# A change to a kernel

A Trainium2 kernel in Tile for eight cores. Each change is traced through the code before it is run; then its result is given, and at the end why.

## The inputs

From the reference program:

~~~python
D_MODEL = 1024
BATCH = 1
SEQ = 512
DEPTH = 2
N_MIXERS = 2
N_POOL_LAYERS = (DEPTH + 1) // 2
N_SSM_LAYERS = DEPTH // 2
RMS_EPS = 1e-5
POOL_WINDOWS = (2, 4, 8, 16)
N_POOL_GROUPS = len(POOL_WINDOWS)
POOL_GROUP = D_MODEL // N_POOL_GROUPS
SSM_EXPAND = 2
D_INNER = SSM_EXPAND * D_MODEL
HEAD_DIM = 64
N_HEADS = D_INNER // HEAD_DIM
N_GROUPS = 4
HEADS_PER_GROUP = N_HEADS // N_GROUPS
D_STATE = 128
CONV_K = 4
CHUNK = 128
CONV_DIM = D_INNER + 2 * N_GROUPS * D_STATE
IN_PROJ_DIM = D_INNER + CONV_DIM + N_HEADS
D_FF = 4 * D_MODEL
kernel_name = "pool_ssd_interleaved_hybrid"
_drawn_inputs = setup_float32
def setup_float32(seed: int = 0) -> dict:
    key = jax.random.key(0)
    ks = jax.random.split(key, 20)
    f32 = jnp.float32
    nrm = lambda k, shape, scale: jax.random.normal(k, shape, f32) * scale
    x = jax.random.normal(ks[0], (BATCH, SEQ, D_MODEL), f32)
    norm_mix_g = 1.0 + nrm(ks[1], (DEPTH, D_MODEL), 0.05)
    norm_mlp_g = 1.0 + nrm(ks[2], (DEPTH, D_MODEL), 0.05)
    pool_w = nrm(ks[3], (N_POOL_LAYERS, N_POOL_GROUPS, POOL_GROUP, POOL_GROUP), POOL_GROUP ** -0.5)
    pool_b = nrm(ks[4], (N_POOL_LAYERS, D_MODEL), 0.02)
    pool_scale = 0.5 + nrm(ks[5], (N_POOL_LAYERS, D_MODEL), 0.05)
    ssm_w_in = nrm(ks[6], (N_SSM_LAYERS, D_MODEL, IN_PROJ_DIM), D_MODEL ** -0.5)
    ssm_conv_w = nrm(ks[7], (N_SSM_LAYERS, CONV_K, CONV_DIM), CONV_K ** -0.5)
    ssm_conv_b = nrm(ks[8], (N_SSM_LAYERS, CONV_DIM), 0.02)
    dt0 = jnp.exp(jax.random.uniform(ks[9], (N_SSM_LAYERS, N_HEADS), f32)
                  * (math.log(0.1) - math.log(0.001)) + math.log(0.001))
    ssm_dt_bias = dt0 + jnp.log(-jnp.expm1(-dt0))
    ssm_a_log = jnp.log(jax.random.uniform(ks[10], (N_SSM_LAYERS, N_HEADS), f32, 1.0, 16.0))
    ssm_d = 1.0 + nrm(ks[11], (N_SSM_LAYERS, N_HEADS), 0.1)
    ssm_norm_g = 1.0 + nrm(ks[12], (N_SSM_LAYERS, D_INNER), 0.05)
    ssm_w_out = nrm(ks[13], (N_SSM_LAYERS, D_INNER, D_MODEL), D_INNER ** -0.5)
    mlp_w1 = nrm(ks[14], (DEPTH, D_MODEL, D_FF), D_MODEL ** -0.5)
    mlp_w2 = nrm(ks[15], (DEPTH, D_FF, D_MODEL), D_FF ** -0.5)
    final_g = 1.0 + nrm(ks[16], (D_MODEL,), 0.05)
    return {"x": x, "norm_mix_g": norm_mix_g, "norm_mlp_g": norm_mlp_g,
            "pool_w": pool_w, "pool_b": pool_b, "pool_scale": pool_scale,
            "ssm_w_in": ssm_w_in, "ssm_conv_w": ssm_conv_w, "ssm_conv_b": ssm_conv_b,
            "ssm_dt_bias": ssm_dt_bias, "ssm_a_log": ssm_a_log, "ssm_d": ssm_d,
            "ssm_norm_g": ssm_norm_g, "ssm_w_out": ssm_w_out,
            "mlp_w1": mlp_w1, "mlp_w2": mlp_w2, "final_g": final_g}
def setup_float32(seed=0):
    import zlib
    import numpy as np
    out = dict(_drawn_inputs(seed))
    spreads = {}
    factors = {'pool_b': 4.522, 'ssm_conv_b': 3.929}
    for name, (base, spread) in spreads.items():
        noise = np.random.default_rng([zlib.crc32(name.encode()), seed]).standard_normal(out[name].shape)
        drawn = base * np.exp(spread * noise) if base else spread * noise
        out[name] = __import__('jax').numpy.asarray(drawn.astype(out[name].dtype))
    for name, factor in factors.items():
        out[name] = (out[name] * factor).astype(out[name].dtype)
    return out
def setup_inputs():
    return {k: jnp.asarray(v).astype(jnp.bfloat16) for k, v in setup_float32(0).items()}
~~~

## The kernel

This version passes the check below. Parts that the changes do not touch are left out, as marked.

~~~python
import numpy as np
import ml_dtypes
import concourse.bass as bass
import concourse.tile as tile
from concourse import mybir
BF = mybir.dt.bfloat16
F32 = mybir.dt.float32
ACT = mybir.ActivationFunctionType
OP = mybir.AluOpType
GROUPS = [list(range(8))]
ALL = ("core_a", "core_b", "hbm")
EPS = 1e-5
SILU_MIN = -44.0
def input_shard_spec():
    return {
        "norm_mlp_g": (None, ALL),
        "final_g": (ALL,),
        "pool_w": (None, ("core_a", "core_b"), None, "hbm"),
        "pool_b": (None, ALL),
        "pool_scale": (None, ALL),
        "ssm_dt_bias": (None, ALL),
        "ssm_a_log": (None, ALL),
# ... lines 23 to 28 left out
TW = 656
# ... lines 30 to 43 left out
def _sel():
    t = np.zeros((8, 512), np.float32)
    for r in range(8):
        t[r, 128 * (r // 2):128 * (r // 2) + 128] = 1.0
    return t.astype(ml_dtypes.bfloat16)
class Buf:
    def __init__(self, pool, tag, shape, dt, bufs, psum=False):
        self.pool, self.tag, self.shape, self.dt, self.bufs = pool, tag, shape, dt, bufs
        self.users = []
        self.tile = None
        self.psum = psum
    @property
    def t(self):
        if self.tile is None:
            self.tile = self.pool.tile(self.shape, self.dt, name=self.tag, tag=self.tag, bufs=self.bufs)
        return self.tile
class SliceOf:
    def __init__(self, b, i):
        self.b, self.i = b, i
    @property
    def t(self):
        return self.b.t[:, self.i, :]
ORDER = []
class Net:
    def __init__(self, t, sem):
        self.t, self.sem = t, sem
        self.tag = "net"
        self.keys = [self]
class Op:
    __slots__ = ("eng", "dur", "fn", "deps", "succ", "bufs", "t0", "prio", "start", "end", "idx", "lab", "names", "lag")
LAT = {"PE": 200, "ACT": 150, "DVE": 130, "POOL": 950, "GP": 110, "SP": 0}
class Plan:
    def __init__(self):
        self.ops = []
        self.last_w = {}
        self.readers = {}
    def add(self, eng, dur, fn, r=(), w=(), t0=0):
        o = Op()
        o.eng, o.dur, o.fn, o.t0 = eng, dur, fn, t0
        o.idx = len(self.ops)
        o.lag = 0
        o.lab = [k.tag if isinstance(k, (Buf, Net)) else (k[0].tag, k[1]) if isinstance(k[0], Buf) else k for k in w]
        deps, bufs = set(), []
        for k in list(r) + list(w):
            b = k[0] if isinstance(k, tuple) else k
            if isinstance(b, Buf) and b not in bufs:
                bufs.append(b)
                b.users.append(o.idx)
        for k in r:
            if k in self.last_w:
                deps.add(self.last_w[k])
            self.readers.setdefault(k, []).append(o.idx)
        for k in w:
            if k in self.last_w:
                deps.add(self.last_w[k])
            deps.update(self.readers.get(k, ()))
            self.last_w[k] = o.idx
            self.readers[k] = []
        deps.discard(o.idx)
        o.deps, o.bufs = sorted(deps), bufs
        self.ops.append(o)
        return o
    def lat(self, a, b):
        if a.eng == b.eng and a.eng == "PE":
            return 0
        return LAT[a.eng] + a.lag
    def priorities(self):
        for o in self.ops:
            o.succ = []
        for o in self.ops:
            for d in o.deps:
                self.ops[d].succ.append(o.idx)
        for o in reversed(self.ops):
            o.prio = o.dur + max([self.lat(o, self.ops[q]) + self.ops[q].prio for q in o.succ], default=0)
# ... lines 118 to 189 left out
    def schedule(self, trials=60):
# ... lines 191 to 193 left out
        best = None
# ... lines 195 to 200 left out
        self.span, self.startt, self.endt = best
        self.order = sorted(range(len(self.ops)), key=lambda i: (self.startt[i], i))
    def follow(self, order):
        self.priorities()
        rank = {i: -k for k, i in enumerate(order)}
        self.span, self.startt, self.endt = self.simulate(rank, 0, order)
        self.order = order
    def fillers(self, fill, tags, warm0):
        spans = {}
        for i, o in enumerate(self.ops):
            for b in o.bufs:
                if b.tag in tags:
                    s = spans.setdefault(b, [self.startt[i], self.endt[i]])
                    s[0], s[1] = min(s[0], self.startt[i]), max(s[1], self.endt[i])
        after, t, prev = {}, warm0, None
        for i in [i for i in self.order if self.ops[i].eng == "PE"]:
            s = self.startt[i]
            if s - t > 220:
                best = None
                for tag, n in tags.items():
                    live = [e for b, (a, e) in spans.items() if b.tag == tag and a < s and e > s - 1]
                    past = sorted(e + 250 for b, (a, e) in spans.items() if b.tag == tag and a < s and e <= s - 1)
                    if len(live) >= n:
                        continue
                    free = n - len(live)
                    lo = max([t] + past[len(past) - free:len(past) - free + 1]) if len(past) >= free else t
                    if best is None or lo < best[0]:
                        best = (lo, tag)
                if best is not None and s - best[0] > 220:
                    n = int((s - best[0] - 100) / (0.512 if prev is not None else 0.9) / 128)
                    after.setdefault(prev, []).append(lambda n=n, tag=best[1]: fill(tag, n))
            t, prev = max(t, self.endt[i]), i
        return after
    def emit(self, after):
        for f in after.get(None, ()):
            f()
        for i in self.order:
            self.ops[i].fn()
            for f in after.get(i, ()):
                f()
def kernel(tc, ins, outs):
# ... lines 242 to 245 left out
    seltab = nc.inline_tensor(_sel(), name="kseltab")
    pid = nc.partition_id()
    grp = pid // 2
    ds = bass.ds
    mm = nc.tensor.matmul
    act = nc.scalar.activation
    vec = nc.vector
    g = nc.gpsimd
    plan = Plan()
    with tc.sbuf_pool(name="const", bufs=1) as cp, tc.sbuf_pool(name="work", bufs=2) as wp, \
            tc.psum_pool(name="psum", bufs=1) as pp:
        x_sb = [cp.tile([128, 2, 1024], BF, name=f"x{i}") for i in range(2)]
        xr = x[0].rearrange("(i j p) d -> i p j d", i=2, j=2, p=128)
        cst = cp.tile([128, TW], BF, name="cst")
        wpool = cp.tile([128, 2, 128], BF, name="wpool")
        scb = cp.tile([128, 128], BF, name="scb")
        pbr = cp.tile([1, 128], BF, name="pbr")
        v0 = cp.tile([128, 4], BF, name="v0")
        with nc.allow_non_contiguous_dma(reason="small vectors"):
            nc.sync.dma_start(x_sb[0][:, 0, :], xr[0, :, 0, :])
            nc.scalar.dma_start(x_sb[0][:, 1, :], xr[0, :, 1, :])
            nc.scalar.preload_act_table_set("natural_log_exp_and_others")
            nc.sync.dma_start(cst[:, 0:400], tab[ds(pid * 128, 128), 0:400])
            nc.sync.dma_start(v0[:, 0:2], ins["norm_mix_g"][0, ds(grp * 256, 256)].rearrange("(r p) -> p r", p=128))
            nc.sync.dma_start(wpool[:], ins["pool_w"][0, 0].rearrange("(c p) o -> p c o", p=128))
            g.dma_start(v0[:, 2:4], ins["norm_mlp_g"][:, :].rearrange("r p -> p r"))
            g.dma_start(scb[:], ins["pool_scale"][0].partition_broadcast(128))
            g.dma_start(pbr[:], ins["pool_b"][:, :])
        NR = 32
        vr = cp.tile([NR, 128], BF, name="vr")
        vec.memset(vr[:], 0.0)
        hv = cp.tile([128, 3, 4], BF, name="hv")
        selt = cp.tile([8, 512], BF, name="selt")
        w1 = [cp.tile([128, 8, 512], BF, name=f"w1_{l}") for l in range(2)]
        w2 = [cp.tile([128, 4, 1024], BF, name=f"w2_{l}") for l in range(2)]
        win = cp.tile([128, 8, 640], BF, name="win")
        wdt = cp.tile([128, 8, 4], BF, name="wdt")
        wo = cp.tile([128, 2, 1024], BF, name="wo")
        def load_w1(l, ks=range(8)):
            for k in ks:
                nc.sync.dma_start(w1[l][:, k, :], ins["mlp_w1"][l, k * 128:(k + 1) * 128, :])
        def load_w2(l, ns=range(2)):
            for n in ns:
                for k in range(4):
                    nc.sync.dma_start(w2[l][:, k, n * 512:(n + 1) * 512],
                                      ins["mlp_w2"][l, k * 128:(k + 1) * 128, n * 512:(n + 1) * 512])
        load_w1(0, range(7))
        def loads_0(payload):
            vec.tensor_copy(w1[0][0:1, 7, 0:1], payload.t[0:1, 0:1])
            load_w1(0, range(7, 8))
# ... lines 296 to 309 left out
        def load_win(c0, off, w):
            for n in range(4):
                ksl = slice(2 * n, 2 * n + 2)
                nc.sync.dma_start(win[:, ksl, c0:c0 + w], wi[:, ksl, ds(off, w)])
        def load_small():
            p = pool_pid[0]
            gq = p // 2
            bc = gq * 128 + (p % 2) * 512
            g.dma_start(vr[6:7, :], ins["norm_mix_g"][1:2, ds(p * 128, 128)])
            g.dma_start(vr[7:8, :], ins["final_g"][:].unsqueeze(0))
            g.dma_start(vr[8:10, :], ins["ssm_norm_g"][0].rearrange("(r p) -> r p", p=128))
            for c in range(2):
                g.dma_start(vr[10 + 4 * c:14 + 4 * c, :], cw[0, :, ds(p * 256 + 128 * c, 128)])
            g.dma_start(vr[18:22, :], cw[0, :, ds(bc + 2048, 128)])
            g.dma_start(vr[26:28, :], cb[0, ds(p * 256, 256)].rearrange("(r p) -> r p", p=128))
            g.dma_start(vr[28:29, :], cb[0:1, ds(bc + 2048, 128)])
            for i, n in enumerate(("ssm_dt_bias", "ssm_a_log", "ssm_d")):
                g.dma_start(hv[:, i, :], ins[n][0].partition_broadcast(128))
        def loads_2(payload):
            vec.tensor_copy(win[0:1, 0, 384:385], payload.t[0:1, 0:1])
            load_win(384, pid * 256, 256)
            for k in range(2):
                for n in range(2):
                    nc.sync.dma_start(wo[:, k, n * 512:(n + 1) * 512],
                                      ins["ssm_w_out"][0, k * 128:(k + 1) * 128, n * 512:(n + 1) * 512])
        ident = cst[:, 272:400]
        tri = cst[:, 400:528]
        slo = cst[:, 528:656]
        ones = cp.tile([128, 128], BF, name="ones")
        vec.memset(ones[:], 1.0)
        epsc = cp.tile([128, 1], F32, name="epsc")
        vec.memset(epsc[:], EPS)
        onec = cp.tile([128, 1], F32, name="onec")
        vec.memset(onec[:], 1.0)
        uin = cp.tile([128, 3, 515], BF, name="uin")
        vec.memset(uin[:, :, 0:3], 0.0)
        vc0 = cp.tile([128, 4], F32, name="vc0")
        stat = cp.tile([128, 8], F32, name="stat")
        rst = cp.tile([128, 4], F32, name="rst")
        blend = cp.tile([128, 4, 144], BF, name="blend")
        vc = cp.tile([128, NR], F32, name="vc")
        abc = cp.tile([128, 4], F32, name="abc")
        dcol = cp.tile([128, 2], F32, name="dcol")
        dd = cp.tile([128, 2, 128], BF, name="dd")
        diag = cp.tile([128, 12, 128], BF, name="diag")
        wo2 = wo
        def B(tag, shape, dt=BF, bufs=2):
            return Buf(wp, tag, shape, dt, bufs)
        def P(tag, bufs=1, dt=F32):
            return Buf(pp, tag, [128, 512], dt, bufs, True)
        def M():
            return P("mm", 4)
        def pe(n, fn, r, w, t0=0):
            return plan.add("PE", n * 0.512, fn, r, w, t0)
        def dve(n, fn, r, w, speed=1, t0=0, k=1):
            return plan.add("DVE", k * 62 + n / (0.96 * speed), fn, r, w, t0)
        def sca(n, fn, r, w, ptr=0, t0=0, k=1):
            return plan.add("ACT", k * (52 + 93 * ptr) + n * 0.84, fn, r, w, t0)
        def gp(n, fn, r, w):
            return plan.add("GP", 60 + n * 2.05, fn, r, w)
        def f2(ap):
            return ap.rearrange("p a f -> p (a f)")
        AG = "R p f -> S p R f"
        ROW = "R p f -> S (R p) f"
        A2A = "R p S f -> S p R f"
        T_AG, T_ROW = 1460, 60
        blocks = [{}]
        old, spare = [], []
        cc, scope = [None], [None]
        def N(name, shape):
            if len(blocks) == 2 and shape == [128, 8, 256]:
                t = old.pop(0)
            elif len(blocks) == 2 and shape == [128, 8, 128]:
                if not spare:
                    t = old.pop(0)
                    spare.extend(f2(t[:])[:, i * 1024:(i + 1) * 1024].rearrange("p (a f) -> p a f", a=8) for i in range(2))
                    b = Net(spare.pop(0), len(blocks[-1]))
                    blocks[-1][b] = t
                else:
                    b = Net(spare.pop(0), len(blocks[-1]))
                    blocks[-1][b] = None
                return b
            else:
                t = cp.tile(shape, BF, name=f"{name}_{len(blocks)}_{len(blocks[-1])}")
            b = Net(t, len(blocks[-1]))
            blocks[-1][b] = t
            return b
        def halves(b):
            n = b.t.shape[-1] // 2
            b.keys = []
            for i in range(2):
                q = Net(b.t[:, :, i * n:(i + 1) * n], b.sem if i == 0 else len(blocks[-1]))
                if i:
                    blocks[-1][q] = None
                b.keys.append(q)
            return b.keys
        def open_block(q):
            if scope[0] is not None:
                scope[0].__exit__(None, None, None)
            scope[0] = tc.collective(replica_groups=GROUPS, shared_outs=[t[:] for t in blocks[q].values() if t is not None], sems=len(blocks[q]))
            cc[0] = scope[0].__enter__()
        def next_block():
            keys = list(blocks[0])
            old.extend(t for t in blocks[0].values() if t is not None and len(t.shape) == 3)
            blocks.append({})
            plan.add("POOL", 300, lambda: open_block(1), [], keys + ["block"])
        def send(dst, src, pattern, dur, keys):
            def fn():
                kw = {"rearrange": pattern} if pattern.startswith("R p S") else {"repeat": pattern}
                sem = cc[0].sems[dst.sem]
                i0 = cc[0].remote_dma_broadcast_einops(dst.t[:], src.t[:], remote_sem=sem, **kw)
                cc[0].wait_inc(sem, i0, acquire=[dst.t[:]])
            o = plan.add("POOL", dur, fn, keys + ["block"], [dst])
            if dur == T_ROW and len(blocks) == 1:
                o.lag = 600
        def rowsum(sq, srcs, n=256):
            sp = P("sm")
            row = B("row", [1, n])
            pe(n * len(srcs) + 100, lambda: [mm(sp.t[:, 0:n], ones[:], q(), start=i == 0, stop=i == len(srcs) - 1)
                                             for i, q in enumerate(srcs)], sq, [sp])
            sca(n, lambda: act(row.t[:], sp.t[0:1, 0:n], ACT.Copy), [sp], [row])
            return row
        def rstd_bc(trow, power, dt, tag, tr=0):
            sp = P("sm")
            t = B("lnt", [128, 256], F32)
            r = B(tag, [128, 256], dt)
            pe(680, lambda: mm(sp.t[:, 0:256], ones[0:8, :], trow.t[:], start=True, stop=True), [trow], [sp], tr)
            sca(256, lambda: act(t.t[:], sp.t[:, 0:256], ACT.Ln, bias=epsc[:], scale=1.0 / 1024), [sp], [t], 1)
            sca(256, lambda: act(r.t[:], t.t[:], ACT.Exp, scale=power), [t], [r])
            return r
# ... lines 440 to 444 left out
        def share(hf, payload, row):
            ag[hf] = N("ag", [128, 8, 256])
            tiny[hf] = N("trow", [8, 256])
            send(ag[hf], payload, AG, T_AG, [payload])
            send(tiny[hf], row, ROW, T_ROW, [row])
        def square(hh):
            hsq = B("hsq", [128, 256])
            sca(256, lambda: act(hsq.t[:], hh.t[:], ACT.Square), [hh], [hsq])
            return hsq
        def pool_consts():
            dve(4, lambda: vec.tensor_copy(vc0[:], v0[:]), [], ["vc0"], 1, 4200)
            dve(128, lambda: vec.tensor_mul(pbr[:], pbr[:], scb[0:1, :]), [], ["pbr"], 2, 4850)
            dve(256, lambda: vec.tensor_tensor(wpool[:], wpool[:], scb[:].unsqueeze(1).to_broadcast([128, 2, 128]), OP.mult),
                [], ["wpool"], 2, 4800)
        pool_pid, pe_pid, row_sent = [], [], [None]
        def pool_stage(hf):
            ag[hf] = N("ag", [128, 8, 256])
            halves(ag[hf])
            hh, hsq = B(f"h{hf}", [128, 256], F32), B("hsq", [128, 256])
            h[hf] = hh
            for c in range(2):
                pool_tokens(hf, c, hh, hsq)
            row = rowsum([(hsq, 0), (hsq, 1)], [lambda: hsq.t[:]])
            tiny[hf] = N("trow", [8, 256])
            send(tiny[hf], row, ROW, T_ROW, [row])
            row_sent[0] = row
        def chans(jj, ic):
            return x_sb[jj // 2][:, jj % 2, ds(pe_pid[0] // 2 * 256 + ic * 128, 128)]
        def pool_tokens(hf, c, hh, hsq):
            jj = 2 * hf + c
            tx = (2900, 3700, 10800, 13200)[jj]
# ... lines 476 to 483 left out
            def rs_():
                act(lt.t[:], stat[:, jj:jj + 1], ACT.Ln, bias=stat[:, 4 + jj:5 + jj])
                act(rst[:, jj:jj + 1], lt.t[:], ACT.Exp, scale=-0.5)
            sca(180, rs_, [("stat", jj), ("stat", 4 + jj)], [lt, ("rst", jj)], 1, 0, 2)
            def bl():
                if jj == 0:
                    vec.tensor_scalar(blend[:, 0, 0:128], cst[:, 0:128], rst[:, 0:1], None, OP.mult)
                else:
                    vec.tensor_scalar(blend[:, jj, :], cst[:, 128:272], rst[:, jj:jj + 1], None, OP.mult)
# ... lines 493 to 501 left out
                def mixf(ic=ic, mix=mix):
                    mm(mix.t[:, 0:128], chans(jj, ic), blend[:, jj, 0:128], start=True, stop=jj == 0)
                    if jj > 0:
                        mm(mix.t[:, 0:16], chans(jj - 1, ic), blend[:, jj - 1, 128:144], start=False, stop=True)
# ... lines 506 to 513 left out
            def resf():
                mm(pps.t[:, 0:128], x_sb[hf][:, c, ds(pe_pid[0] * 128, 128)], ident, start=True, stop=False)
                mm(pps.t[:, 0:128], pbr[:], ones[0:1, :], start=False, stop=False)
            pe(362, resf, ["pbr", "peid"], [pps], max(tg, tx))
            def poolf():
                for ic in range(2):
                    mm(pps.t[:, 0:128], wpool[:, ic, :], mixT.t[:, ic, :], start=False, stop=ic == 1)
# ... lines 521 to 531 left out
            if jj == 3:
                dve(1, lambda: loads_2(payload), [payload, "loads_1"], ["loads_2"])
        def pre_gain(hf, gcol, key):
            hh = h[hf]
            b = hg[hf] = B(f"hg{hf}", [128, 256], F32)
            dve(256, lambda: vec.tensor_scalar(b.t[:], hh.t[:], gcol, None, OP.mult), [hh, (hh, 0), (hh, 1), key], [b], 1.3)
        def update(hf, t, gcol, key):
            payload = B("payload", [128, 256])
            hgb, ho = hg[hf], h[hf]
            hn = h[hf] = B(f"h{hf}", [128, 256], F32)
            dve(256, lambda: vec.scalar_tensor_tensor(payload.t[:], t.t[:, 0:256], gcol, hgb.t[:], OP.mult, OP.add),
                [t, hgb, key], [payload], 0.8)
            dve(256, lambda: vec.tensor_add(hn.t[:], ho.t[:], t.t[:, 0:256]), [ho, (ho, 0), (ho, 1), t], [hn])
            return payload, square(hn)
        def mlp(l, hf, pieces=((0, 256),)):
# ... lines 547 to 550 left out
            for mp in range(2):
# ... lines 552 to 554 left out
                def upf(m, q, ks, first, last, p=p, mp=mp):
                    o = m * 256 + q * 128
                    for k in ks:
                        c0 = (2 * mp + m) * 128
                        mm(p.t[:, o:o + 128], w1[l][:, k, c0:c0 + 128], a.t[:, k, q * 128:(q + 1) * 128],
                           start=first and k == 0, stop=last and k == 7)
                for i, (ks, tw, q, m) in enumerate(parts):
                    one = len(split) == 1
                    first, last = one or i == 0, one or i == 7
                    more = [] if one or i == 0 else [(p, 0, 0)] if i < 7 else [(p, y, z) for y in range(2) for z in range(2)]
                    pe(128 * len(ks), lambda m=m, q=q, ks=ks, f=upf, first=first, last=last: f(m, q, ks, first, last),
                       [a.keys[q], ("w1", l)] + more, [(p, m, q)], tw)
                pk = [(p, m, q) for m in range(2) for q in range(2)]
                for m0, m1 in (((0, 2),), ((0, 1), (1, 2)))[mp] if late else ():
                    n = 256 * (m1 - m0)
                    r = B("relu", [128, n], BF, 4)
                    sca(n, lambda p=p, m0=m0, m1=m1, r=r: act(r.t[:], p.t[:, m0 * 256:m1 * 256], ACT.Relu), pk, [r])
                    dve(n, lambda r=r, q0=2 * mp + m0, q1=2 * mp + m1: vec.tensor_mul(f2(u.t[:, q0:q1, :]), r.t[:], r.t[:]),
                        [r], [(u, 2 * mp + m) for m in range(m0, m1)], 2)
                for m in () if late else range(2):
                    r = B("relu", [128, 256], BF, 4)
                    dve(256, lambda p=p, m=m, r=r: vec.scalar_tensor_tensor(r.t[:], p.t[:, m * 256:(m + 1) * 256], 0.0, r1.t[:],
                                                                            OP.max, OP.mult), pk + [r1], [r], 0.8)
                    sca(256, lambda r=r, q=2 * mp + m: act(u.t[:, q, :], r.t[:], ACT.Square), [r], [(u, 2 * mp + m)])
            uk = [(u, k) for k in range(4)]
            res = []
            for t0, n in pieces:
                src = B("rss" if n == 256 else "rsq", [128, 8, n])
                per = 512 // n
                def part(p, off, c, ks, t0=t0, n=n):
                    for k in ks:
                        mm(p.t[:, off:off + n], w2[l][:, k, c * 128:(c + 1) * 128], u.t[:, k, t0:t0 + n],
                           start=k == 0, stop=k == 3)
                for cp_ in range(8 // per):
                    p = M()
                    cs = range(per * cp_, per * cp_ + per)
                    if cp_ == 0 and n == 256:
                        p2 = M()
                        pe(1536, lambda p=p, p2=p2: [part(p, 0, 0, range(3)), part(p2, 0, 1, range(3))], uk[:3] + [("w2", l)], [p, p2],
                           12400 if l == 0 and hf == 0 else 0)
                        pe(512, lambda p=p, p2=p2: [part(p, 0, 0, [3]), part(p2, 0, 1, [3])], uk[3:], [p, p2])
                        for i, q in enumerate((p, p2)):
                            sca(256, lambda q=q, i=i, src=src: act(src.t[:, i, :], q.t[:, 0:256], ACT.Copy), [q], [(src, i)])
                        continue
                    for c in cs:
                        pe(4 * n, lambda p=p, c=c, part=part, n=n, per=per: part(p, c % per * n, c, range(4)), uk + [("w2", l)], [(p, c % per)],
                           (12400 if c < 4 else 14800) if l == 0 and hf == 0 else 0)
                    pk = [(p, i) for i in range(per)]
                    o = lambda src=src, cs=cs: f2(src.t[:, cs[0]:cs[-1] + 1, :])
                    if n < 256 and cp_ % 2 == 0:
                        dve(512, lambda p=p, o=o: vec.tensor_copy(o(), p.t[:]), pk, [(src, c) for c in cs])
                    else:
                        sca(512, lambda p=p, o=o: act(o(), p.t[:], ACT.Copy), pk, [(src, c) for c in cs])
                dst = N("rsd", [128, 8, 256]) if n == 256 else N("rsq", [128, 8, n])
                send(dst, src, A2A, T_AG * n // 256, [(src, i) for i in range(8)])
                if l == 1 and hf == 1:
                    t = P("tp" if t0 == 0 else "y")
                    def red(t=t, dst=dst, n=n):
                        for k in range(8):
                            mm(t.t[:, 0:n], ident, dst.t[:, k, :], start=k == 0, stop=k == 7)
                    pe(8 * n, red, [dst], [t])
                    res.append(t)
                    continue
                s4, s2, s1 = B("s4", [128, 4, n]), B("s2", [128, 2, n]), B("s1", [128, n])
                dve(4 * n, lambda dst=dst, s4=s4: vec.tensor_add(s4.t[:], dst.t[:, 0:4, :], dst.t[:, 4:8, :]), [dst], [s4], 2)
                dve(2 * n, lambda s2=s2, s4=s4: vec.tensor_add(s2.t[:], s4.t[:, 0:2, :], s4.t[:, 2:4, :]), [s4], [s2], 2)
                dve(n, lambda s1=s1, s2=s2: vec.tensor_add(s1.t[:], s2.t[:, 0, :], s2.t[:, 1, :]), [s2], [s1], 2)
                t = B("st", [128, n])
                dve(n, lambda t=t, s1=s1: vec.tensor_mul(t.t[:], s1.t[:], r1.t[:]), [s1, r1], [t], 2)
                res.append(t)
            return res
        def ssm_consts():
            vps = P("tb", 1, BF)
            pe(64, lambda: nc.tensor.transpose(vps.t[:, 0:NR], vr[:], ident[0:NR, 0:NR]), [], [vps], 21000)
            dve(32, lambda: vec.tensor_copy(vc[:], vps.t[:, 0:NR]), [vps], ["vc"])
            sca(4, lambda: act(abc[:], hv[:, 1, :], ACT.Exp), [], ["abc"], 0, 21000)
            dve(4, lambda: vec.tensor_scalar(abc[:], abc[:], -1.0, None, OP.mult), [], ["abc"])
            def dcs():
                for j in range(2):
                    vec.tensor_copy(dcol[0:64, j:j + 1], hv[0:64, 2, 2 * j:2 * j + 1])
                    vec.tensor_copy(dcol[64:128, j:j + 1], hv[64:128, 2, 2 * j + 1:2 * j + 2])
            dve(4, dcs, [], ["dcol"], 1, 21000, 4)
            dve(256, lambda: [vec.tensor_scalar(dd[:, j, :], ident, dcol[:, j:j + 1], None, OP.mult) for j in range(2)],
                ["dcol"], ["dd"], 1.3, 0, 2)
            for q in range(6):
                dve(256, lambda q=q: [vec.tensor_scalar(diag[:, i, :], ident, vc[:, 10 + i:11 + i], None, OP.mult)
                                      for i in (2 * q, 2 * q + 1)], ["vc"], [("diag", q // 2)], 1.3, 0, 2)
            for k in range(2):
                dve(1024, lambda k=k: vec.tensor_scalar(wo2[:, k, :], wo[:, k, :], vc[:, 8 + k:9 + k], None, OP.mult),
                    ["vc"], [("wo2", k)], 3, 30500)
        def ssm_in(hf):
            d = {}
            a, tr = ag[hf], tiny[hf]
            r1 = rstd_bc(tr, -0.5, F32, "r1")
            dp = M()
            def dtf():
                for j in range(2):
                    for k in range(8):
                        mm(dp.t[:, 4 * j:4 * j + 4], a.t[:, k, j * 128:(j + 1) * 128], wdt[:, k, :], start=k == 0, stop=k == 7)
            def dtr_():
                for j in range(2):
                    mm(dp.t[:, 8 + j:9 + j], tr.t[:, j * 128:(j + 1) * 128], ones[0:8, 0:1], start=True, stop=True)
            pe(740, dtf, [a], [(dp, 0)])
            pe(120, dtr_, [tr], [(dp, 1)])
            rc, dtr = B("rc", [128, 2], F32), B("dtr", [128, 2, 4], F32)
            na, dt = B("na", [128, 2, 4], F32), B("dt", [128, 2, 4], F32)
            adt, ec = B("adt", [128, 2, 4]), B("ec", [128, 2, 4])
            def rcf():
                act(rc.t[:], dp.t[:, 8:10], ACT.Ln, bias=epsc[:], scale=1.0 / 1024)
                act(rc.t[:], rc.t[:], ACT.Exp, scale=-0.5)
            sca(180, rcf, [(dp, 1)], [rc], 1, 0, 2)
            dve(140, lambda: [vec.scalar_tensor_tensor(dtr.t[:, j, :], dp.t[:, 4 * j:4 * j + 4], rc.t[:, j:j + 1],
                                                       hv[:, 0, :], OP.mult, OP.add) for j in range(2)],
                [rc, (dp, 0)], [dtr], 1, 0, 2)
            dve(10, lambda: vec.scalar_tensor_tensor(na.t[:], dtr.t[:], -1.0, dtr.t[:], OP.mult, OP.min), [dtr], [na])
            def naf():
                act(na.t[:], na.t[:], ACT.Exp)
                act(na.t[:], na.t[:], ACT.Ln, bias=onec[:])
            sca(220, naf, [], [na], 1, 0, 2)
# ... lines 674 to 682 left out
                def f(i, j):
                    for k in range(8):
                        mm(p.t[:, i * 256:(i + 1) * 256], win[:, k, j * 128:(j + 1) * 128], a.t[:, k, :], start=k == 0, stop=k == 7)
# ... lines 686 to 709 left out
                def convf(q=q, js=js):
                    for i, j in enumerate(js):
                        for k in range(4):
                            mm(q.t[:, i * 256:(i + 1) * 256], diag[:, 4 * j + k, :],
                               uin[:, j, 256 * hf + k:256 * hf + k + 256], start=k == 0, stop=k == 3)
                pe(1024 * m, convf, [("uin", hf, name), ("uin", 0, name)] + [("diag", j) for j in js], [q])
                cv = B("cv", [128, m, 256])
                def cvf(q=q, js=js, cv=cv):
                    for i, j in enumerate(js):
                        act(cv.t[:, i, :], q.t[:, i * 256:(i + 1) * 256], ACT.Identity, bias=vc[:, 26 + j:27 + j])
# ... lines 720 to 731 left out
            def zvf():
                vec.tensor_tensor(zv.t[:], p.t[:].rearrange("p (a f) -> p a f", a=2), rb(), OP.mult)
# ... lines 734 to 746 left out
            def abf():
                for hd in range(4):
                    mm(ab.t[:, hd * 128:(hd + 1) * 128], lh.t[:, hd, :], tri, start=True, stop=True)
# ... lines 750 to 759 left out
            def tbf():
                for j in range(2):
                    nc.tensor.transpose(tb.t[:, j * 128:(j + 1) * 128], xs.t[:, j, cs], ident)
                if not last:
                    nc.tensor.transpose(tb.t[:, 256:384], bc.t[:, 0, cs], ident)
# ... lines 765 to 770 left out
                def ebf():
                    for hd in range(4):
                        mm(eb.t[:, hd * 128:(hd + 1) * 128], ec.t[:, c, hd:hd + 1].to_broadcast([128, 128]), ident,
                           start=True, stop=True)
# ... lines 775 to 777 left out
                def csf():
                    vec.tensor_tensor(csT.t[:], eb4(), bc.t[:, 1, cs].unsqueeze(1).to_broadcast([128, 4, 128]), OP.mult)
                    vec.tensor_copy(cdec.t[:], eb4()[:, :, 127])
# ... lines 781 to 815 left out
        def ssm_out(hf, c, d):
# ... lines 817 to 824 left out
                def f(p=p, cp_=cp_):
                    for o in range(4):
                        for k in range(2):
                            c0 = (4 * cp_ + o) * 128
                            mm(p.t[:, o * 128:(o + 1) * 128], wo2[:, k, c0:c0 + 128], yz.t[:, k, cs], start=k == 0, stop=k == 1)
# ... lines 830 to 839 left out
            def f():
                for q in range(4):
                    mm(p.t[:, q * 128:(q + 1) * 128], selt[:, q * 128:(q + 1) * 128], trow.t[:], start=True, stop=True)
# ... lines 843 to 849 left out
            def m():
                for q in range(4):
                    mm(total.t[:, 0:128], ident, s4.t[:, q, :], start=q == 0, stop=q == 3)
# ... lines 853 to 859 left out
            send(ag[hf].keys[c], payload, AG, T_AG // 2, [payload])
        def final(hf, t0, n, t):
            m = n // 128
            sl = slice(t0, t0 + n)
            fb, hn, hsq = B("payload", [128, n]), B("hfin", [128, n], F32), B("hsq", [128, n])
            hgb, ho = hg[hf], h[hf]
            dve(n, lambda: vec.scalar_tensor_tensor(fb.t[:], t.t[:, 0:n], fin_g, hgb.t[:, sl], OP.mult, OP.add),
                [t, hgb, "vc"], [fb], 0.8)
            dve(n, lambda: vec.tensor_add(hn.t[:], ho.t[:, sl], t.t[:, 0:n]), [ho, (ho, 0), (ho, 1), t], [hn])
            sca(n, lambda: act(hsq.t[:], hn.t[:], ACT.Square), [hn], [hsq])
            sp, tb = P("sm"), P("tb", 1, BF)
            pay, dst = B("fpay", [128, m, 130], BF, 3), N("fdst", [128, m, 8, 130])
            dve(2, lambda: vec.memset(pay.t[:, :, 128:130], 0.0), [], [(pay, 0)])
            pe(50 * m, lambda: [mm(sp.t[:, j:j + 1], hsq.t[:, j * 128:(j + 1) * 128], ones[:, 0:1], start=True, stop=True)
                                for j in range(m)], [hsq], [sp])
            pe(n, lambda: [nc.tensor.transpose(tb.t[:, j * 128:(j + 1) * 128], fb.t[:, j * 128:(j + 1) * 128], ident)
                           for j in range(m)], [fb], [tb])
            sca(2, lambda: act(pay.t[:, :, 128], sp.t[:, 0:m], ACT.Copy), [sp], [(pay, 0)])
            dve(n, lambda: vec.tensor_copy(pay.t[:, :, 0:128], tb.t[:, 0:n].rearrange("p (a f) -> p a f", a=m)),
                [tb], [(pay, 1)], 2)
            send(dst, pay, "R p t f -> S p t R f", T_AG * n // 256, [(pay, 0), (pay, 1)])
            fs = B("fs", [128, m], F32)
            dve(20, lambda: vec.tensor_reduce(fs.t[:], dst.t[:, :, :, 128], mybir.AxisListType.X, OP.add), [dst], [fs])
            def fsf():
                act(fs.t[:], fs.t[:], ACT.Ln, bias=epsc[:], scale=1.0 / 1024)
                act(fs.t[:], fs.t[:], ACT.Exp, scale=-0.5)
            sca(180, fsf, [], [fs], 1, 0, 2)
            for j in range(m):
                o = Net(x_sb[hf][:, t0 // 128 + j, :].rearrange("p (a f) -> p a f", a=8), 0)
                dve(1024, lambda j=j, o=o: vec.tensor_scalar(o.t[:], dst.t[:, j, :, 0:128], fs.t[:, j:j + 1], None, OP.mult),
                    [dst, fs], [o], 3)
                r0 = hf * 256 + t0 + j * 128
                plan.add("SP", 600, lambda o=o, r0=r0: nc.sync.dma_start(out[0, r0:r0 + 128, :], f2(o.t[:])), [o], [("out", hf, r0)])
        mix_g1, fin_g, mlp_g1 = vc[:, 6:7], vc[:, 7:8], vc0[:, 3:4]
        plan.add("PE", 10, lambda: pe_pid.append(nc.tensor.partition_id()), [], ["peid"], 2500)
        pool_consts()
        pool_stage(0)
        plan.add("GP", 1100, lambda: pool_pid.append(g.partition_id()), [row_sent[0]], ["poolid"])
        plan.add("GP", 4800, load_small, [], ["poolid"])
        pool_stage(1)
        ssm_consts()
        d = [None, None]
        for hf in range(2):
            pre_gain(hf, mix_g1, "vc")
            payload, hsq = update(hf, mlp(0, hf)[0], mix_g1, "vc")
            share(hf, payload, rowsum([hsq], [lambda hsq=hsq: hsq.t[:]]))
        for hf in range(2):
            d[hf] = ssm_in(hf)
        next_block()
        def late_loads():
            g.tensor_copy(w1[1][0:8, :, 0:1], tiny_in[1].t[:, 0:8].unsqueeze(2))
            g.tensor_copy(w2[1][0:8, :, 0:1024:512], tiny_in[1].t[:, 0:8].rearrange("p (a b) -> p a b", b=2))
            load_w1(1)
            load_w2(1)
        tiny_in = list(tiny)
        plan.add("SP", 15000, late_loads, [tiny_in[1]], [("w1", 1), ("w2", 1)])
        for hf in range(2):
            pre_gain(hf, mlp_g1, "vc0")
            ag[hf] = N("ag", [128, 8, 256])
            halves(ag[hf])
            d[hf]["h"], h[hf], d[hf]["hsq"] = h[hf], B(f"h{hf}", [128, 256], F32), B("hsq", [128, 256])
            for c in range(2):
                scan(hf, c, d[hf])
                ssm_out(hf, c, d[hf])
            hsq = d[hf]["hsq"]
            row = rowsum([(hsq, 0), (hsq, 1)], [lambda hsq=hsq: hsq.t[:]])
            tiny[hf] = N("trow", [8, 256])
            send(tiny[hf], row, ROW, T_ROW, [row])
        for hf in range(2):
            pre_gain(hf, fin_g, "vc")
            pieces = ((0, 256),) if hf == 0 else ((0, 128), (128, 128))
            for (t0, n), t in zip(pieces, mlp(1, hf, pieces)):
                final(hf, t0, n, t)
        def fill(tag, n):
            p = P(tag, 4 if tag == "mm" else 1)
            for c in range(0, n, 4):
                w = 128 * min(4, n - c)
                mm(p.t[:, 0:w], ones[:], ones[:, 0:1].to_broadcast([128, w]), start=True, stop=True)
        if ORDER:
            plan.follow(ORDER)
        else:
            plan.schedule()
        eng = mybir.EngineType
        with tc.manual_schedule(engines={eng.PE, eng.DVE, eng.Activation, eng.Pool, eng.SP}):
            open_block(0)
            plan.emit(plan.fillers(fill, {"y": 1, "tp": 1, "sm": 1, "mm": 4}, 500))
            scope[0].__exit__(None, None, None)
~~~

## The check

Each version is built for the chip and then run in the instruction-level simulator with its race detector on. The run must end, and the outputs must be finite and agree with the reference within bounds. A version can fail by a data race, a semaphore race, a deadlock, NaN or inf, wrong values, a read of memory that it has not written, or a refusal by the build. The simulator fills memory that was never written with NaN and refuses most reads of bytes that still belong to an earlier tile. Tile gives a tile its slot at its first write; tiles of one tag take their slots in the order in which the code first writes them, while other ready work may be reordered; a deadlock over slots is found when the kernel is built. The race detector takes semaphore waits and drains, with what follows from them, as order. Queue order serves between TensorE's matmuls and transposes, except in the row-tile case below; on another engine it does not order a compute instruction's write after an earlier compute instruction's read, whatever the distance. It also counts as data races, when nothing orders them, two engines on one PSUM bank and 32-partition quadrant, reads included; two matmuls from different row tiles of one tiling mode into one bank and quadrant; and two Pool instructions in which different Q7 cores both read or both write the same 16 partitions, the cores being counted from each operand's start partition. A wait on an engine's compute instruction covers its earlier compute instructions. Most reads of SBUF or PSUM bytes last written under another tensor's name are refused, padding included.

## Change 1, to the kernel above

~~~diff
--- before.py
+++ after.py
@@ -63,7 +63,33 @@
     @property
     def t(self):
         return self.b.t[:, self.i, :]
-ORDER = []
+ORDER = [
+    450, 0, 4, 5, 6, 21, 20, 1, 7, 8, 11, 9, 22, 3, 2, 12, 10, 13, 23, 28, 24, 14, 26, 25, 15, 27, 17, 18, 19, 16,
+    29, 30, 31, 33, 34, 32, 35, 36, 101, 37, 38, 91, 92, 104, 39, 93, 94, 95, 96, 97, 40, 41, 98, 103, 102, 99,
+    105, 42, 107, 106, 100, 108, 88, 43, 109, 48, 111, 44, 110, 46, 89, 112, 113, 47, 45, 55, 90, 54, 118, 117,
+    56, 120, 57, 119, 49, 114, 50, 58, 62, 115, 53, 121, 59, 51, 60, 52, 72, 123, 122, 61, 73, 63, 116, 84, 124,
+    82, 65, 66, 78, 69, 142, 125, 64, 79, 67, 70, 148, 76, 74, 138, 149, 80, 126, 75, 83, 143, 87, 68, 144, 77,
+    81, 71, 145, 150, 146, 127, 151, 147, 139, 152, 128, 154, 153, 140, 129, 156, 155, 130, 141, 131, 167, 132,
+    136, 163, 133, 267, 166, 134, 164, 168, 135, 157, 86, 165, 161, 137, 85, 158, 160, 159, 215, 162, 169, 181,
+    216, 182, 183, 184, 217, 194, 170, 218, 206, 171, 219, 195, 172, 220, 205, 173, 174, 221, 175, 179, 185, 196,
+    207, 176, 222, 186, 177, 340, 208, 197, 187, 178, 198, 188, 199, 180, 189, 236, 200, 190, 191, 209, 268, 223,
+    201, 248, 210, 224, 202, 301, 211, 203, 247, 225, 212, 237, 238, 213, 249, 192, 227, 257, 239, 214, 204, 228,
+    240, 241, 271, 274, 193, 250, 272, 242, 275, 243, 277, 244, 304, 226, 251, 305, 245, 269, 229, 307, 258, 270,
+    230, 308, 231, 252, 278, 273, 312, 302, 232, 253, 259, 276, 303, 246, 279, 233, 309, 260, 254, 280, 234, 341,
+    265, 281, 344, 235, 261, 310, 287, 255, 313, 385, 345, 306, 266, 349, 288, 377, 380, 256, 342, 311, 262, 381,
+    350, 315, 343, 314, 347, 282, 285, 317, 263, 346, 323, 352, 316, 264, 348, 283, 378, 324, 284, 351, 379, 289,
+    353, 318, 386, 383, 355, 319, 354, 321, 382, 320, 325, 357, 291, 356, 322, 361, 358, 292, 384, 326, 359, 327,
+    286, 360, 387, 293, 365, 362, 290, 328, 363, 388, 367, 329, 330, 392, 389, 364, 331, 390, 294, 368, 394, 366,
+    295, 332, 391, 393, 395, 396, 296, 369, 334, 397, 298, 335, 297, 398, 299, 411, 337, 300, 370, 399, 333, 371,
+    336, 338, 401, 400, 372, 339, 373, 402, 376, 374, 403, 375, 412, 405, 404, 462, 407, 413, 463, 406, 414, 517,
+    408, 516, 418, 409, 410, 468, 476, 423, 415, 475, 477, 416, 470, 421, 422, 417, 469, 419, 424, 420, 464, 427,
+    478, 425, 428, 465, 467, 426, 466, 437, 479, 439, 481, 480, 440, 473, 482, 471, 434, 474, 441, 433, 472, 429,
+    435, 430, 500, 502, 432, 501, 499, 431, 436, 503, 486, 438, 506, 483, 495, 507, 442, 510, 494, 505, 497, 512,
+    508, 496, 484, 509, 513, 511, 498, 485, 514, 489, 504, 487, 491, 515, 538, 490, 443, 527, 528, 488, 529, 444,
+    492, 540, 445, 531, 493, 446, 539, 541, 448, 542, 447, 449, 530, 543, 451, 544, 452, 532, 453, 518, 454, 533,
+    519, 455, 520, 545, 521, 546, 534, 535, 547, 522, 536, 548, 537, 456, 457, 523, 460, 524, 458, 461, 525, 459,
+    526,
+]
 class Net:
     def __init__(self, t, sem):
         self.t, self.sem = t, sem
@@ -227,7 +253,7 @@
                     if best is None or lo < best[0]:
                         best = (lo, tag)
                 if best is not None and s - best[0] > 220:
-                    n = int((s - best[0] - 100) / (0.512 if prev is not None else 0.9) / 128)
+                    n = int((s - best[0] - 100) / (0.512 if s > 8000 else 0.9) / 128)
                     after.setdefault(prev, []).append(lambda n=n, tag=best[1]: fill(tag, n))
             t, prev = max(t, self.endt[i]), i
         return after
@@ -254,6 +280,8 @@
     plan = Plan()
     with tc.sbuf_pool(name="const", bufs=1) as cp, tc.sbuf_pool(name="work", bufs=2) as wp, \
             tc.psum_pool(name="psum", bufs=1) as pp:
+        ones = cp.tile([128, 128], BF, name="ones")
+        vec.memset(ones[:], 1.0)
         x_sb = [cp.tile([128, 2, 1024], BF, name=f"x{i}") for i in range(2)]
         xr = x[0].rearrange("(i j p) d -> i p j d", i=2, j=2, p=128)
         cst = cp.tile([128, TW], BF, name="cst")
@@ -335,8 +363,6 @@
         ident = cst[:, 272:400]
         tri = cst[:, 400:528]
         slo = cst[:, 528:656]
-        ones = cp.tile([128, 128], BF, name="ones")
-        vec.memset(ones[:], 1.0)
         epsc = cp.tile([128, 1], F32, name="epsc")
         vec.memset(epsc[:], EPS)
         onec = cp.tile([128, 1], F32, name="onec")
@@ -348,6 +374,8 @@
         rst = cp.tile([128, 4], F32, name="rst")
         blend = cp.tile([128, 4, 144], BF, name="blend")
         vc = cp.tile([128, NR], F32, name="vc")
+        dg = cp.tile([128, 128], BF, name="dg")
+        last_out = cp.tile([64, 1024], BF, name="last_out")
         abc = cp.tile([128, 4], F32, name="abc")
         dcol = cp.tile([128, 2], F32, name="dcol")
         dd = cp.tile([128, 2, 128], BF, name="dd")
@@ -376,7 +404,7 @@
         blocks = [{}]
         old, spare = [], []
         cc, scope = [None], [None]
-        def N(name, shape):
+        def N(name, shape, dt=BF):
             if len(blocks) == 2 and shape == [128, 8, 256]:
                 t = old.pop(0)
             elif len(blocks) == 2 and shape == [128, 8, 128]:
@@ -390,7 +418,7 @@
                     blocks[-1][b] = None
                 return b
             else:
-                t = cp.tile(shape, BF, name=f"{name}_{len(blocks)}_{len(blocks[-1])}")
+                t = cp.tile(shape, dt, name=f"{name}_{len(blocks)}_{len(blocks[-1])}")
             b = Net(t, len(blocks[-1]))
             blocks[-1][b] = t
             return b
@@ -579,8 +607,8 @@
             uk = [(u, k) for k in range(4)]
             res = []
             for t0, n in pieces:
-                src = B("rss" if n == 256 else "rsq", [128, 8, n])
-                per = 512 // n
+                src = B("rss" if n == 256 else "rsq" if n == 128 else "rse", [128, 8, n])
+                per = min(512 // n, 4)
                 def part(p, off, c, ks, t0=t0, n=n):
                     for k in ks:
                         mm(p.t[:, off:off + n], w2[l][:, k, c * 128:(c + 1) * 128], u.t[:, k, t0:t0 + n],
@@ -602,18 +630,13 @@
                     pk = [(p, i) for i in range(per)]
                     o = lambda src=src, cs=cs: f2(src.t[:, cs[0]:cs[-1] + 1, :])
                     if n < 256 and cp_ % 2 == 0:
-                        dve(512, lambda p=p, o=o: vec.tensor_copy(o(), p.t[:]), pk, [(src, c) for c in cs])
+                        dve(n * per, lambda p=p, o=o, w=n * per: vec.tensor_copy(o(), p.t[:, 0:w]), pk, [(src, c) for c in cs])
                     else:
-                        sca(512, lambda p=p, o=o: act(o(), p.t[:], ACT.Copy), pk, [(src, c) for c in cs])
+                        sca(n * per, lambda p=p, o=o, w=n * per: act(o(), p.t[:, 0:w], ACT.Copy), pk, [(src, c) for c in cs])
                 dst = N("rsd", [128, 8, 256]) if n == 256 else N("rsq", [128, 8, n])
                 send(dst, src, A2A, T_AG * n // 256, [(src, i) for i in range(8)])
                 if l == 1 and hf == 1:
-                    t = P("tp" if t0 == 0 else "y")
-                    def red(t=t, dst=dst, n=n):
-                        for k in range(8):
-                            mm(t.t[:, 0:n], ident, dst.t[:, k, :], start=k == 0, stop=k == 7)
-                    pe(8 * n, red, [dst], [t])
-                    res.append(t)
+                    res.append(dst)
                     continue
                 s4, s2, s1 = B("s4", [128, 4, n]), B("s2", [128, 2, n]), B("s1", [128, n])
                 dve(4 * n, lambda dst=dst, s4=s4: vec.tensor_add(s4.t[:], dst.t[:, 0:4, :], dst.t[:, 4:8, :]), [dst], [s4], 2)
@@ -625,23 +648,24 @@
             return res
         def ssm_consts():
             vps = P("tb", 1, BF)
-            pe(64, lambda: nc.tensor.transpose(vps.t[:, 0:NR], vr[:], ident[0:NR, 0:NR]), [], [vps], 21000)
+            pe(64, lambda: nc.tensor.transpose(vps.t[:, 0:NR], vr[:], ident[0:NR, 0:NR]), [], [vps], 16400)
             dve(32, lambda: vec.tensor_copy(vc[:], vps.t[:, 0:NR]), [vps], ["vc"])
-            sca(4, lambda: act(abc[:], hv[:, 1, :], ACT.Exp), [], ["abc"], 0, 21000)
+            sca(4, lambda: act(abc[:], hv[:, 1, :], ACT.Exp), [], ["abc"], 0, 18600)
             dve(4, lambda: vec.tensor_scalar(abc[:], abc[:], -1.0, None, OP.mult), [], ["abc"])
             def dcs():
                 for j in range(2):
                     vec.tensor_copy(dcol[0:64, j:j + 1], hv[0:64, 2, 2 * j:2 * j + 1])
                     vec.tensor_copy(dcol[64:128, j:j + 1], hv[64:128, 2, 2 * j + 1:2 * j + 2])
-            dve(4, dcs, [], ["dcol"], 1, 21000, 4)
+            dve(4, dcs, [], ["dcol"], 1, 18600, 4)
             dve(256, lambda: [vec.tensor_scalar(dd[:, j, :], ident, dcol[:, j:j + 1], None, OP.mult) for j in range(2)],
                 ["dcol"], ["dd"], 1.3, 0, 2)
             for q in range(6):
                 dve(256, lambda q=q: [vec.tensor_scalar(diag[:, i, :], ident, vc[:, 10 + i:11 + i], None, OP.mult)
                                       for i in (2 * q, 2 * q + 1)], ["vc"], [("diag", q // 2)], 1.3, 0, 2)
+            dve(128, lambda: vec.tensor_scalar(dg[:], ident, fin_g, None, OP.mult), ["vc"], ["dg"], 1.3)
             for k in range(2):
                 dve(1024, lambda k=k: vec.tensor_scalar(wo2[:, k, :], wo[:, k, :], vc[:, 8 + k:9 + k], None, OP.mult),
-                    ["vc"], [("wo2", k)], 3, 30500)
+                    ["vc"], [("wo2", k)], 3, 26500)
         def ssm_in(hf):
             d = {}
             a, tr = ag[hf], tiny[hf]
@@ -890,8 +914,46 @@
                     [dst, fs], [o], 3)
                 r0 = hf * 256 + t0 + j * 128
                 plan.add("SP", 600, lambda o=o, r0=r0: nc.sync.dma_start(out[0, r0:r0 + 128, :], f2(o.t[:])), [o], [("out", hf, r0)])
+        def last_terms(hf):
+            hi, lo = B("hhi", [128, 256], BF, 1), B("hlo", [128, 256], BF, 1)
+            hk = [h[hf], (h[hf], 0), (h[hf], 1)]
+            sca(256, lambda hh=h[hf]: act(hi.t[:], hh.t[:], ACT.Copy), hk, [hi])
+            dve(256, lambda hh=h[hf]: vec.tensor_sub(lo.t[:], hh.t[:], hi.t[:]), hk + [hi], [lo])
+            return hi, lo
+        def final_t(hf, t0, n, dst, hi, lo, i):
+            tags = ((P("tp"), P("y")), (M(), M()), (M(), M()))[i]
+            mats = (lambda: ident, lambda: dg[:])
+            for q in range(2):
+                def early(q=q):
+                    for k, v in enumerate((hi, lo)):
+                        mm(tags[q].t[0:n, 0:128], v.t[:, t0:t0 + n], mats[q](), start=k == 0, stop=False)
+                pe(256, early, [hi, lo, "dg"], [tags[q]])
+            for q in range(2):
+                def red(q=q):
+                    for k in range(8):
+                        mm(tags[q].t[0:n, 0:128], dst.t[:, k, :], mats[q](), start=False, stop=k == 7)
+                pe(1024, red, [dst], [tags[q]])
+            pay, every = B("fpay2", [n, 65], F32, 3), N("fdst", [n, 8, 65], F32)
+            scr = B("fsq", [n, 128])
+            sca(128, lambda: act(scr.t[:], tags[0].t[0:n, 0:128], ACT.Square, accum_out=pay.t[:, 64:65]),
+                [tags[0]], [scr, (pay, 0)], 1)
+            dve(128, lambda: vec.tensor_copy(pay.t[:, 0:64].bitcast(BF), tags[1].t[0:n, 0:128]), [tags[1]], [(pay, 1)])
+            send(every, pay, AG, T_AG * n // 256, [(pay, 0), (pay, 1)])
+            fs = B("fs", [n, 1], F32)
+            dve(20, lambda: vec.tensor_reduce(fs.t[:], every.t[:, :, 64], mybir.AxisListType.X, OP.add),
+                [every], [fs])
+            def fsf():
+                act(fs.t[:], fs.t[:], ACT.Ln, bias=epsc[0:n, :], scale=1.0 / 1024)
+                act(fs.t[:], fs.t[:], ACT.Exp, scale=-0.5)
+            sca(180, fsf, [], [fs], 1, 0, 2)
+            where = (x_sb[1][:, 0, :], x_sb[1][0:64, 1, :], last_out[:])[i]
+            o = Net(where.rearrange("p (a f) -> p a f", a=8), 0)
+            dve(1024, lambda: vec.tensor_scalar(o.t[:], every.t[:, :, 0:64].bitcast(BF), fs.t[:, 0:1], None, OP.mult),
+                [every, fs], [o], 3)
+            r0 = hf * 256 + t0
+            plan.add("SP", 600, lambda: nc.sync.dma_start(out[0, r0:r0 + n, :], f2(o.t[:])), [o], [("out", hf, r0)])
         mix_g1, fin_g, mlp_g1 = vc[:, 6:7], vc[:, 7:8], vc0[:, 3:4]
-        plan.add("PE", 10, lambda: pe_pid.append(nc.tensor.partition_id()), [], ["peid"], 2500)
+        plan.add("PE", 10, lambda: pe_pid.append(nc.tensor.partition_id()), [], ["peid"], 1500)
         pool_consts()
         pool_stage(0)
         plan.add("GP", 1100, lambda: pool_pid.append(g.partition_id()), [row_sent[0]], ["poolid"])
@@ -925,11 +987,12 @@
             row = rowsum([(hsq, 0), (hsq, 1)], [lambda hsq=hsq: hsq.t[:]])
             tiny[hf] = N("trow", [8, 256])
             send(tiny[hf], row, ROW, T_ROW, [row])
-        for hf in range(2):
-            pre_gain(hf, fin_g, "vc")
-            pieces = ((0, 256),) if hf == 0 else ((0, 128), (128, 128))
-            for (t0, n), t in zip(pieces, mlp(1, hf, pieces)):
-                final(hf, t0, n, t)
+        pre_gain(0, fin_g, "vc")
+        final(0, 0, 256, mlp(1, 0)[0])
+        hi, lo = last_terms(1)
+        pieces = ((0, 128), (128, 64), (192, 64))
+        for i, ((t0, n), dst) in enumerate(zip(pieces, mlp(1, 1, pieces))):
+            final_t(1, t0, n, dst, hi, lo, i)
         def fill(tag, n):
             p = P(tag, 4 if tag == "mm" else 1)
             for c in range(0, n, 4):
@@ -942,5 +1005,5 @@
         eng = mybir.EngineType
         with tc.manual_schedule(engines={eng.PE, eng.DVE, eng.Activation, eng.Pool, eng.SP}):
             open_block(0)
-            plan.emit(plan.fillers(fill, {"y": 1, "tp": 1, "sm": 1, "mm": 4}, 500))
+            plan.emit(plan.fillers(fill, {"y": 1, "tp": 1, "sm": 1, "mm": 4}, 450))
             scope[0].__exit__(None, None, None)
~~~

### Trace

1. The diff, hunk by hunk.
- `ORDER` becomes a fixed list, so `plan.follow(ORDER)` replaces `schedule()`.
- In `fillers` the divisor test becomes `s > 8000`, and `warm0` goes from 500 to 450.
- `ones` and its memset move to the front.
- New SBUF tiles `dg` [128,128] and `last_out` [64,1024].
- `N` takes a dtype.
- `mlp`: tag `rse`, `per = min(512 // n, 4)`, copies of width `n * per`; the `red` block goes and `dst` is returned.
- `ssm_consts`: earlier t0 values and one new op that writes `dg`.
- New `last_terms` (tags `hhi`, `hlo`) and `final_t` (banks `tp`, `y`, `mm`; tags `fpay2`, `fsq`, `fs`; nets `fdst` in F32).
- The tail calls use pieces 128, 64, 64; `peid` t0 is 1500.

2. Numbering the ops. From the end, `final_t` adds 11 ops per call: early, early, red, red, Square, copy, send, reduce, fsf, scale, store. Three calls are 33 ops. With 548 as the highest index they are 516–526, 527–537 and 538–548. The third piece's send is then 515. A piece of `mlp(1, 1)` has 2×(4 PE + 1 copy) + 1 send = 11, so the pieces are 483–493, 494–504 and 505–515. `final(0)` has 15 ops, 447–461, and `last_terms` is 462 and 463. Index 450 is then `vec.memset(pay.t[:, :, 128:130], 0.0)`, which has no dependency and stands first in the list. The numbering fits.

3. Can a listed order put a reader before its writer in the tail? For i=0: `462 … 463 … 517, 408, 516`, then `518 … 519 … 520 … 521 … 522 … 523 … 524 … 525 … 526`. For i=1: `527, 528 … 529 … 531 … 530 … 532 … 533 … 534, 535 … 536 … 537`; Square 531 reads only `tags[0]`, whose red is 529. For i=2: `538 … 540 … 539, 541 … 542 … 543 … 544 … 545 … 546 … 547 … 548`; 540 needs early 538 only. Sends 504, 515 and 493 precede 529, 540 and 518. Every edge points forward.

4. The transpose of `vr` carries no plan dependency (`[], [vps], 16400`), so the list alone keeps it after `load_small`. Could it be emitted first and read the memset zeros? Counting back from `pre_gain(0, mix_g1)` at 87, `ssm_consts` is 72–86: transpose 72, `vc` 73, `abc` 74 and 75, `dcol` 76, `dd` 77, diag 78–83, `dg` 84, `wo2` 85 and 86. `load_small` sits between the two `pool_stage` calls; the op counts of `pool_tokens` are left out, yet the two stages are near equal, so it lies around 40. Every index from 0 through 60 is listed before 72 or directly in front of it (`…59, 51, 60, 52, 72`). The loads are emitted first, and Tile then orders the transpose after the DMAs. The `hv` readers 74 and 76 come later still.

5. Ops 85 and 86 scale `wo` in place, also with no dependency on `loads_2`. That op is at most 71, and `68, 144, 77, 81, 71` stands well before `157, 86 … 85`. So the loads of `wo` are emitted first; the lowered 26500 only changes the planned time.

6. `dg` reads `fin_g`, assigned in the line `mix_g1, fin_g, mlp_g1 = …` before `ssm_consts()` is called. Its key "vc" orders it behind 73, and 84 follows 73. The early matmuls list "dg". Written before read.

7. Block change. `next_block` writes every key of block 0. Counting on: `mlp(0, 1)` ends at 173, its update and share at 174–180, and the two early ops 267 and 340 are the `mlp_g1` gains, which need only `h`. So `next_block` is 265 and `late_loads` 266, listed `341, 265` and later `306, 266`. The trow send 180 is long past. `ssm_in`'s op bodies are partly left out, so readers among 181–264 cannot all be matched by name; 235, 255, 256 and 261 to 264 come after 265, and whether one reads a block 0 net is not printed.

8. PSUM slots, tag `mm`, four deep, by first write. Tiles opened by 418, 468, 476 and 423 fill the slots. 419 and then 425 and 427 read out the tiles of 418 and 423 before 437 and 439. 479 and 481 free one for 434; 473 and 471 free another before 429 takes two, with 441 having freed 439's tile. 435 frees one for 500. In the middle, 486, 506, 495 and 510 are four live; 509, 498, 514 and 487 read them, with 489 opened after 509. Last: 489's tile, then 538, 527 and 528 make four; 492 reads 489's tile before 539 needs a slot. No PE write waits for a reader that stands behind it.

9. Are `tp` and `y` free at 516 and 517? Their earlier users belong to the pool stage and the scan, up to 388. Ops 356 and 388, the last of them in the list, precede 517. `mlp(1, 0)` and `final(0)` use `mm`, `sm` and `tb`. A filler takes a tag only when `len(live) < n`, and the span from early to the copy counts as live, so it cannot intrude in the open group.

10. Accumulation. `early` gives `start=k == 0` with `stop=False`; `red` adds with `start=False` and ends at k=7. `tags[0]` and `tags[1]` are separate tiles, so separate banks. The Trainium skill's PSUM page says a first matmul clears the written bits of its whole bank in the quadrants written; no other group uses those banks meanwhile. In `part` with n=64, offsets 0, 64, 128, 192 share a bank, but each op runs k=0..3 complete before the next start, so a clear never meets an unfinished group. Copy width 256 matches what was written.

11. Values. lhsT `v.t[:, t0:t0 + n]` is [128, n], rhs is `ident` or `dg`, output [n,128]: tokens on partitions. hi + lo restores `h`, and the eight slices add the MLP term. For (1,1) the `st` multiply was never reached before either; scaling by `r1` happens in the relu branch. Square with `accum_out` gives sums of the unscaled row, and `dg` gives the gained row. `fs` is exp(-0.5·ln(sum/1024 + eps)). The result is the RMS norm.

12. Payload bytes: columns 0–63 as 128 bf16 values by VectorE, column 64 by ScalarE. All 260 bytes are written before the send, which reads keys 0 and 1. `every` is [n,8,65] F32, all eight slots filled by AG. `every.t[:, :, 0:64].bitcast(BF)` is [n,8,128] with even offsets. Square reads one bank and the copy another, so the two engines do not share a bank.

13. Destinations. `x_sb[1][0:64, 1, :]` and `last_out` hold 64 rows; slot 0 holds 128. The old pool reads of `x_sb[1]` are ordered by Tile. `N("rsq", [128, 8, 64])` matches neither reuse shape, so it is a new tile in `blocks[1]`, listed at `open_block(1)` since that runs at emission; `sems` grows with it. The 128-wide piece still pops one old tile, as many pops as before.

14. Two-deep tag `fs`: first writes 545, 534, 456, 523. 547 and 536 read the first two before 456 and 523. `rse` has two buffers for two pieces; `fpay2` three for three; `hhi` and `hlo` one each. Growth is near 11 KiB of SBUF and no total can be formed.

15. Fillers: a gap above 220 gives at least int(120/0.9/128)=1 matmul, so n is not zero. The first filler reads `ones`, memset before the plan is emitted.

16. Weighing. The riskiest access is the unkeyed read of `vr` by op 72, closed by the list placing all of 0–60 before it. Second is the order of `mm` slots, closed by 492 ahead of 539. What stays unseen is `simulate` and the `ssm_in` readers around 265. No printed line leads to a failure; the forecast is a pass.

Verdict before the run: it passes the check (chance of passing: 82 in 100).

### Result

The version passed the check.

## Why change 1 passed

A near version produced NaN or inf:

~~~text
concourse.bass_interp.WorkerFailure: Worker process crashed during simulation: 6 (exit code 1)
Worker 6 raised bass_rust.NonfiniteError: fpay_1811 has 1 nan elements, 0.01201923076923077%
~~~

From that version to this one (the hunks that bear on the fault; one other is left out):

~~~diff
--- before.py
+++ after.py
@@ -404,5 +405,5 @@
         old, spare = [], []
         cc, scope = [None], [None]
-        def N(name, shape):
+        def N(name, shape, dt=BF):
             if len(blocks) == 2 and shape == [128, 8, 256]:
                 t = old.pop(0)
@@ -418,5 +419,5 @@
                 return b
             else:
-                t = cp.tile(shape, BF, name=f"{name}_{len(blocks)}_{len(blocks[-1])}")
+                t = cp.tile(shape, dt, name=f"{name}_{len(blocks)}_{len(blocks[-1])}")
             b = Net(t, len(blocks[-1]))
             blocks[-1][b] = t
@@ -933,12 +934,12 @@
                         mm(tags[q].t[0:n, 0:128], dst.t[:, k, :], mats[q](), start=False, stop=k == 7)
                 pe(1024, red, [dst], [tags[q]])
-            pay, every = B("fpay", [n, 130], BF, 3), N("fdst", [n, 8, 130])
+            pay, every = B("fpay2", [n, 65], F32, 3), N("fdst", [n, 8, 65], F32)
             scr = B("fsq", [n, 128])
-            sca(128, lambda: act(scr.t[:], tags[0].t[0:n, 0:128], ACT.Square, accum_out=pay.t[:, 128:130].bitcast(F32)),
+            sca(128, lambda: act(scr.t[:], tags[0].t[0:n, 0:128], ACT.Square, accum_out=pay.t[:, 64:65]),
                 [tags[0]], [scr, (pay, 0)], 1)
-            dve(128, lambda: vec.tensor_copy(pay.t[:, 0:128], tags[1].t[0:n, 0:128]), [tags[1]], [(pay, 1)])
+            dve(128, lambda: vec.tensor_copy(pay.t[:, 0:64].bitcast(BF), tags[1].t[0:n, 0:128]), [tags[1]], [(pay, 1)])
             send(every, pay, AG, T_AG * n // 256, [(pay, 0), (pay, 1)])
             fs = B("fs", [n, 1], F32)
-            dve(20, lambda: vec.tensor_reduce(fs.t[:], every.t[:, :, 128:130].bitcast(F32), mybir.AxisListType.XY, OP.add),
+            dve(20, lambda: vec.tensor_reduce(fs.t[:], every.t[:, :, 64], mybir.AxisListType.X, OP.add),
                 [every], [fs])
             def fsf():
@@ -948,5 +949,5 @@
             where = (x_sb[1][:, 0, :], x_sb[1][0:64, 1, :], last_out[:])[i]
             o = Net(where.rearrange("p (a f) -> p a f", a=8), 0)
-            dve(1024, lambda: vec.tensor_scalar(o.t[:], every.t[:, :, 0:128], fs.t[:, 0:1], None, OP.mult),
+            dve(1024, lambda: vec.tensor_scalar(o.t[:], every.t[:, :, 0:64].bitcast(BF), fs.t[:, 0:1], None, OP.mult),
                 [every, fs], [o], 3)
             r0 = hf * 256 + t0
~~~

It could most easily have broken in the payload that packs bf16 values and an fp32 row sum into one tile. These lines keep it right: `B("fpay2", [n, 65], F32, 3)`, `accum_out=pay.t[:, 64:65]` and `pay.t[:, 0:64].bitcast(BF)`. The sum is one true fp32 element. Each other fp32 element is two finite bf16 values, and the half that supplies its exponent is a finite bf16's, so it cannot be NaN or inf.

The near version declared `B("fpay", [n, 130], BF, 3)` and wrote the sum through `pay.t[:, 128:130].bitcast(F32)`. Seen as bf16, the low half of a sum is arbitrary mantissa bits, and some patterns are NaN. The message fits: one nan in 0.01202% means 8320 elements, which is 64 × 130, one of the two 64-row payloads. `final`'s `fpay` with m=2 has 33280. Likely the check ran where `send` read the tile; the message names no instruction.

The deciding rule is that finiteness is judged in the dtype of the view through which an operand is read; `send` reads `src.t[:]` with no bitcast, so there it is the declared one. The message's count fits this, with 130 bf16 columns in 64 rows; the message does not state it. `N(..., dt=BF)` carries F32 to `every`, and `every.t[:, :, 0:64].bitcast(BF)` unpacks it. The near version on a chip is not run.

The trace in hindsight. Step 12 is nearest the deciding place: it checks that all 260 bytes are written and that the bitcast shapes fit, but not whether either dtype view can look like NaN. Step 16 ranked `vr` as the riskiest access instead.

Step 3's "540 needs early 538 only" holds among the early ops alone: `red` also reads `dst`, so 540 needs send 515 too, as that step's next lines use. Step 7's "need only `h`" leaves out the key "vc0", which op 1 writes long before 267. Step 11's "hi + lo restores `h`" is true only up to the rounding of `lo` to bf16.

The op numbers, the 11 KiB growth (14956 − 4160 = 10796 bytes) and the `fs` order recount correctly. Steps 4 (`load_small` "around 40"), 7, 8 and 9 lean on left-out lines. The pass settles their doubts for the simulator: the `vr` loads, block change and slots held.

To carry over. When a change packs fp32 and bf16 values into one tile through `bitcast`, check that every element is finite in the dtype of each view through which it is read, which is the tile's declared dtype where the read, such as a send of the whole tile, takes no bitcast: two finite bf16 values make a finite fp32, while the halves of an fp32 need not be finite bf16.
